# A change to a kernel

A Trainium2 kernel in raw Bass. Each change is traced through the code before it is run; then its result is given, and at the end why.

## The inputs

From the reference program:

~~~python
D_MODEL = 1024
BATCH = 1
SEQ = 1024
DEPTH = 1
DEC_BATCH = 8
DEC_SEQ = 4
PAST_LEN = 512
PAGE_SIZE = 128
CONV_W = D_MODEL // 4
POOL_W = D_MODEL // 4
N_HEADS = 8
HEAD_DIM = (D_MODEL - CONV_W - POOL_W) // N_HEADS
NSA_W = N_HEADS * HEAD_DIM
KV_HEADS = 2
GQA_GROUP = N_HEADS // KV_HEADS
KV_W = KV_HEADS * HEAD_DIM
CONV_WIDTH = 31
CONV_BUF = CONV_WIDTH - 1
POOL_WINDOWS = (2, 4, 8, 16)
POOL_GROUP_W = POOL_W // len(POOL_WINDOWS)
POOL_BUF = max(POOL_WINDOWS) - 1
CMP_STRIDE = 16
CMP_BLOCK = 2 * CMP_STRIDE
SLC_BLOCK = 64
SLC_TOPK = 16
WINDOW = 512
Q_BLOCK = 128
NUM_BUCKETS = 32
MAX_DISTANCE = 128
D_FF = -(-(8 * D_MODEL) // (3 * 256)) * 256
EPS = 1e-6
NEG = -1e30
FORCE = 1e4
OFF_POOL = 2 * CONV_W
OFF_Q = OFF_POOL + POOL_W
OFF_KV = OFF_Q + NSA_W
OFF_GATE = OFF_KV + 6 * KV_W
IN_W = OFF_GATE + 3 * N_HEADS
kernel_name = 'hybrid_conv_pool_nsa_decoder_step'
~~~

The reference program's inputs, by name, type and shape:

~~~text
x_prompt: float32 [1, 1024, 1024]
x_sample: float32 [8, 4, 1024]
cache_cmp_kv: float32 [1, 40, 128, 2, 2, 64]
cache_slc_kv: float32 [1, 40, 128, 2, 2, 64]
cache_win_kv: float32 [1, 8, 512, 2, 2, 64]
state_conv: float32 [1, 8, 30, 256]
state_pool: float32 [1, 8, 15, 256]
page_table: int32 [8, 4]
rel_bias: float32 [32, 8]
norm1: float32 [1, 1024]
w_in: float32 [1, 1024, 2072]
conv_dw: float32 [1, 31, 256]
conv_b: float32 [1, 256]
conv_ln_g: float32 [1, 256]
conv_ln_b: float32 [1, 256]
pool_w: float32 [1, 4, 64, 64]
pool_scale: float32 [1, 256]
cmp_pe_k: float32 [1, 32, 64]
cmp_wk: float32 [1, 32, 64, 64]
cmp_pe_v: float32 [1, 32, 64]
cmp_wv: float32 [1, 32, 64, 64]
w_out: float32 [1, 1024, 1024]
norm2: float32 [1, 1024]
w_gu: float32 [1, 1024, 5632]
w_down: float32 [1, 2816, 1024]
final_norm: float32 [1024]
~~~

## The kernel

This version passes the check below. Parts that the changes do not touch are left out, as marked.

~~~python
import math
from contextlib import ExitStack
import numpy as np
import concourse.bass as bass
from concourse import mybir
F32 = mybir.dt.float32
F32R = mybir.dt.float32r
I32 = mybir.dt.int32
ALU = mybir.AluOpType
ACT = mybir.ActivationFunctionType
AX = mybir.AxisListType.X
P = 128
D = 1024
T = 1024
NB, NS = 8, 4
TS = NB * NS
TT = T + TS
NT = T // P
KD = D // P
PAST, PAGE = 512, 128
NPG = PAST // PAGE
CONV_W, POOL_W, NH, HD, KVH = 256, 256, 8, 64, 2
GQ = NH // KVH
# ... lines 24 to 26 left out
STRIDE, CBLK, WINDOW = 16, 32, 512
NCMP = T // STRIDE - 1
# ... lines 29 to 31 left out
EPS, NEG = 1e-6, -1e30
OFF_POOL, OFF_Q = 2 * CONV_W, 2 * CONV_W + POOL_W
OFF_KV = OFF_Q + NH * HD
KVC = 6 * KVH * HD
KVG = KVC + 3 * NH
# ... lines 37 to 43 left out
NF = KF // FT
# ... lines 45 to 50 left out
C_ID, C_OH, C_MN, C_MW, C_MC = 0, 128, 416, 480, 484
C_GM, C_VA, C_IW, C_FX, C_SEL, C_END = 612, 636, 637, 639, 669, 925
# ... lines 53 to 58 stand in the diff
    big = e + (np.log(np.maximum(n, 1).astype(np.float32) / e) / math.log(MAXD / e) * (BUCKETS - e)).astype(np.int32)
    return np.where(n < e, n, np.minimum(big, BUCKETS - 1))
# ... lines 61 to 69 left out
def constants():
# ... lines 71 to 90 left out
        for br in range(3):
# ... lines 92 to 97 left out
    tri = np.where(np.arange(P)[:, None] >= np.arange(P)[None, :], NEG, 0).astype(np.float32)
# ... lines 99 to 101 left out
SJOBS = [(G, br) for G in range(2) for br in range(3)]
NSJ = len(SJOBS)
def s_width(j):
    return P if SJOBS[j][1] == 0 else PAST + TS
def s_groups(j):
# ... lines 107 to 139 stand in the diff
NZ = len(ZTILES) + GQ
EARLY_CP = 3
def turn_units():
    keys = [("cp", b, kv) for b in range(EARLY_CP) for kv in range(2)]
# ... lines 144 to 146 left out
    for j in range(-2, NSJ):
        if j + 2 < NSJ and SJOBS[j + 2][1] > 0:
            keys += [("kp", j + 2, b) for b in range(4)]
        if j >= 0:
            keys += [("P", j, k) for k in range(len(s_groups(j)))]
# ... lines 152 to 164 stand in the diff
        def sem(name):
            return ctx.enter_context(nc.semaphore(name))
        def sb(name, shape, at=ctx, dt=F32):
            return at.enter_context(nc.sbuf_tensor(name, shape, dt))
# ... lines 169 to 172 left out
        bank = [t[:, 512 * k:512 * k + 512] for t in (psA, psB, psC, psD) for k in range(2)]
        scores = [psA, psB]
        cpk = sb("cpk", [P, C_END])
        avg = sb("avg", [P, P])
        featT = sb("featT", [P, KD, TT])
# ... lines 178 to 183 stand in the diff
        posk = small[:, 37:39]
        sums = [small[:, 41:45], small[:, 45:49]]
        rec = [small[:, 49:53], small[:, 60:64]]
# ... lines 187 to 189 left out
        kvtok = sb("kvtok", [P, NT + 1, KVG], mid)
        qT = sb("qT", [P, GQ, TT], mid)
        keysT = sb("keysT", [P, 2, T], mid)
        knewT = sb("knewT", [P, 2, TS], mid)
        btab = sb("btab", [P, NH, 256], mid)
        ctab = sb("ctab", [P, NH, CMPN], mid)
        stab = sb("stab", [P, 320], mid)
        tri = sb("tri", [P, P], mid)
# ... lines 198 to 228 left out
        lastT = stin[0:32, :, :]
        early.close()
# ... lines 231 to 238 stand in the diff
        kcT = sb("kcT", [P, KC_N - 1], late)
        vcT = sb("vcT", [P, KC_N - 1], late)
        vctok = sb("vctok", [P, 3, P], late)
        probT = [probTb[:, k, :] for k in range(NPT)]
# ... lines 243 to 250 left out
        WP = (64, T, 5 * P)
        wide = sb("wide", [P, 2, GQ, WP[1]], late2)
        narrow = sb("narrow", [P, 2 * GQ * (WP[2] + WP[0])], late2)
        sprob = [narrow[:, WP[2] * k:WP[2] * k + WP[2]] for k in range(2)]
# ... lines 255 to 268 stand in the diff
            return pages[:, 4 * pj + b] if pj < 2 else \
                wide[:, pj - 2, b, :].rearrange("p (n c) -> p n c", n=NPG)
# ... lines 271 to 292 left out
        names = (
            "const_in table_in gain_in x_in0 x_in1 x_in2 x_in3 x_in4 x_in5 x_in6 x_in7 x_in8 state_in w_in0 w_in1 w_in2 kvw_in chan_in poolw_in "
            "tri_in table_mm table_ev fvec_ev fvec_out btab_in tsel_done prep "
            "sq_done ms_done rstd_done xn_done turn_x evac_xa evac_xd state_turn state_ev "
            "z_mm sig_done glu_done zc_done kv_mm kv_ev gates_done valid_done last_out "
# ... lines 298 to 304 stand in the diff
        s = {n: sem(n) for n in names}
        cpage = [sem(f"cmp_page{b}") for b in range(NB)]
        block = ctx.enter_context(nc.Block())
# ... lines 308 to 313 stand in the diff
            parts = []
            if at < T:
                n = min(w, T - at)
                parts.append((0, n, t[:, c, start + at:start + at + n]))
# ... lines 318 to 320 left out
        def half(w, par):
# ... lines 322 to 338 left out
        def _(sp):
# ... lines 340 to 411 left out
            sp.wait_ge(s["late_zero"], 2)
            def load_cmpw(q):
                kv, l0 = q // 4, 8 * (q % 4)
                if q >= 3:
                    sp.wait_ge(s["cmpw_used"], q - 2)
# ... lines 417 to 420 left out
            def load_pages(pj):
                G, br = pj // 2, 1 + pj % 2
                if pj == 2:
                    sp.wait_ge(s["cmpw_used"], 8)
                for b in range(4):
                    slot = page_slot(pj, b)
                    if pj < 2:
                        sp.wait_ge(s["turn_fill"], UNIT[("cp", 4 * pj + b, 1)] + 1)
# ... lines 429 to 437 left out
            load_pages(0)
            for q in range(3, 8):
# ... lines 440 to 453 stand in the diff
                slot = raw(m, m % 2)
                cols = slice(P * m, P * m + P)
                sp.dma_start(slot[:, 0:4, :], A["w_out"][0, 0:512, cols].rearrange("(k p) n -> p k n", p=P)
                             ).then_inc(s[f"raw_in{m % 2}"], 16)
                for g in range(KVH):
                    rows = 512 + GQ * HD * g
                    sp.dma_start(slot[HD * g:HD * g + HD, 4:8, :], A["w_out"][0, rows:rows + GQ * HD, cols].rearrange(
                        "(r d) n -> d r n", d=HD)).then_inc(s[f"raw_in{m % 2}"], 16)
# ... lines 462 to 473 left out
            sp.dma_start(gB[:, :], A["final_norm"][None, :].to_broadcast([P, D])).then_inc(s["gain3_in"], 16)
# ... lines 475 to 483 left out
        def _(pe):
# ... lines 485 to 538 left out
            for m in range(1, NZ):
# ... lines 540 to 548 left out
                if m == 7:
# ... lines 550 to 554 left out
                    for c in range(2):
                        turn_tile(bank[7][0:TS, P * c:P * c + P], newcols[:, c, :], P)
                        mm = turn_tile(bank[7][0:TS, 256 + P * c:256 + P * c + P], newcols[:, 2 + c, :], P)
                    mm.then_inc(s["last_turn"], 1)
            nturn = [0]
            def turn(key, parts, first=None):
                u = UNIT[key]
# ... lines 562 to 568 stand in the diff
                mm.then_inc(s["turn_fill"], 1)
# ... lines 570 to 572 left out
            def channel_mean(src, done):
                for n, (at, w) in enumerate(lnchunks):
                    for c in range(2):
                        mm = pe.matmul(bank[4 + n][:, 0:w], avg[:, :], src(c, at, w), start=(c == 0), stop=(c == 1))
                mm.then_inc(s[done], 1)
# ... lines 578 to 581 left out
            for i in range(NT + 1):
# ... lines 583 to 585 left out
                for hf in range(2):
                    for k in range(KD):
                        mm = pe.matmul(bank[2 * (i % 2) + hf][0:n, 0:hk], featT[:, k, P * i:P * i + n],
                                       kvw[:, k, hk * hf:hk * hf + hk], start=(k == 0), stop=(k == KD - 1))
                mm.then_inc(s["kv_mm"], 1)
# ... lines 591 to 663 left out
            def values(j, k):
# ... lines 665 to 668 left out
                pe.wait_ge(s["turn_drain"], UNIT[("P", j, k)] + 1)
                if br == 0:
                    mm = pe.matmul(o[:, 0:P], pt[:, 0:P], vctok[:, 1 + i, :], start=True, stop=True)
                else:
                    for b in range(4):
                        r = slice(32 * b, 32 * b + 32)
                        ob = o[r, P * br:P * br + P]
                        if k == 0:
                            slot = page_slot(2 * i + br - 1, b)
                            for x in range(NPG):
                                mm = pe.matmul(ob, pt[:, P * x + 32 * b:P * x + 32 * b + 32], slot[:, x, P:2 * P],
                                               start=(x == 0), stop=False)
                        else:
                            c = 256 * br + P
                            mm = pe.matmul(ob, pt[0:TS, 32 * b:32 * b + 32], kvtok[0:TS, NT, c:c + P],
                                           start=False, stop=True)
                mm.then_inc(s["probT_used"], 1)
            def turn_out(o):
                pe.wait_ge(s["out_done"], 1 + o)
                turn(("o", o), [(0, P, osmp[o])])
            pend = []
            for j in range(-2, NSJ):
# ... lines 691 to 694 left out
                pe.wait_ge(s["exp_done"], j + 1)
                for k, grp in enumerate(s_groups(j)):
# ... lines 697 to 699 left out
                    pend.append((j, k))
                if j == 3:
                    turn_out(0)
            values(*pend.pop())
# ... lines 704 to 748 stand in the diff
            p_values(*pend.pop())
            def unit_chunk(par, nk, mH, mL, n, ready):
                at, cw = chunks[n]
                for k in range(nk):
                    ready(n, k)
                    for wt, mv in ((wH, mH), (wH, mL), (wL, mH)):
                        mm = pe.matmul(bank[3 * par + n][:, 0:cw], wt[:, par, k, :], mv[:, k, at:at + cw],
                                       start=(k == 0 and mv is mH and wt is wH), stop=(k == nk - 1 and wt is wL))
                if n == 2:
                    mm.then_inc(s["unit_mm"], 1)
# ... lines 759 to 763 left out
            def turn_back(u0, srcT, m):
                for q in range(3):
# ... lines 766 to 768 left out
                    for x in range(3):
                        i = 3 * q + x
                        n = tile_rows(i)
                        mm = turn_tile(bank[6 + q0[0] % 2][0:n, P * x:P * x + P], srcT[:, P * i:P * i + n], P)
# ... lines 773 to 779 stand in the diff
                         lambda n, k: pe.wait_ge(s["mixL_done"], k + 1) if m == n == 0 else None)
# ... lines 781 to 807 left out
            def dn(f, w):
                last = not isinstance(f, int) or f < NF - 1
# ... lines 810 to 830 left out
        def _(sc_):
# ... lines 832 to 873 left out
            def drain(key, copies):
                u = UNIT[key]
                assert u == nturn[0]
                nturn[0] += 1
                sc_.wait_ge(s["turn_fill"], u + 1)
                for dst, srcfn in copies:
                    op = sc_.copy(dst, srcfn(bank[4 + u % 2]))
                op.then_inc(s["turn_drain"], 1)
# ... lines 882 to 914 left out
            for c in range(2):
                sc_.wait_ge(s["pool_mm"], c + 1)
                for n, (at, w) in enumerate(chunks):
                    op = sc_.activation(featT[:, 2 + c, at:at + w], bank[POOL_BANKS[c][n]][:, 0:w], ACT.Copy,
                                        scale=pscale[:, c:c + 1])
                op.then_inc(s["mix_done"], 1)
            sc_.activation(kvtok[:, 0:NT, KVC:KVG], kvtok[:, 0:NT, KVC:KVG], ACT.Sigmoid).then_inc(s["gates_done"], 1)
            sc_.activation(kvtok[0:TS, NT, KVC:KVG], kvtok[0:TS, NT, KVC:KVG], ACT.Sigmoid).then_inc(s["gates_done"], 1)
            for w in range(2):
                drain(("knew", w), [(knewT[:, w, :], lambda b: b[:, 0:TS])])
            for ty in range(4):
                for hf in range(2):
                    dst = (ckT[:, NB * PAST:], cvT[:, NB * PAST:], keysT[:, 0], keysT[:, 1])[ty]
                    drain(("kT", ty, hf), [(dst[:, 512 * hf:512 * hf + 512], lambda b: b)])
            for kv in range(2):
# ... lines 930 to 936 stand in the diff
                for b_ in range(4):
                    kb = KUNIT[("kp", j, b_)]
                    if kb >= 2:
                        sc_.wait_ge(s["keys_used"], kb - 1)
                    drain(("kp", j, b_), [(kpT[kb % 2], lambda b: b)])
            def drain_prob(j, k):
                pu = PUNIT[("P", j, k)]
                if pu >= NPT:
                    sc_.wait_ge(s["probT_used"], pu - NPT + 1)
                grp = s_groups(j)[k]
                n, w = grp[0][1], P * len(grp)
                drain(("P", j, k), [(probT[pu % NPT][0:n, 0:w], lambda b: b[0:n, 0:w])])
            def expo(j):
                G, br = SJOBS[j]
                sc_.wait_ge(s["score_in"], j + 1)
                if j >= 2:
                    sc_.wait_ge(s["turn_fill"], UNIT[("P", j - 2, len(s_groups(j - 2)) - 1)] + 1)
                sc_.activation(sprob[j % 2][:, 0:s_width(j)], scores[j % 2][:, 0:s_width(j)], ACT.Exp,
                               bias=nmax[:, j % 4:j % 4 + 1], accum_out=sums[G][:, br:br + 1]).then_inc(s["exp_done"], 1)
            def drain_out(o):
                copies = []
                for g in range(KVH):
                    gp = slice(HD * g, HD * g + HD)
# ... lines 960 to 962 left out
                drain(("o", o), copies)
            for j in range(-2, NSJ):
# ... lines 965 to 970 left out
                for k in range(len(s_groups(j))):
                    drain_prob(j, k)
                    if k == 0 and j + 1 < NSJ:
                        expo(j + 1)
                if j == 3:
# ... lines 976 to 1021 stand in the diff
                if at:
                    sc_.wait_ge(s["sq3"], at)
                sc_.activation(sqb2[base - 1][0:n, :], xt[0:n, i, :], ACT.Square, accum_out=stat[0:n, i:i + 1]
                               ).then_inc(s["sq3"], 1)
            sqb2 = [aH_sq, sqb]
# ... lines 1027 to 1033 stand in the diff
                    round_w(m + 1, (m + 1) % 2, KD)
                sc_.wait_ge(s["unit_mm"], m + 1)
# ... lines 1036 to 1052 left out
            def gu(f, w):
                par = gu_par[0] % 2
                gu_par[0] += 1
                for x in range(2 * FT):
# ... lines 1057 to 1060 left out
                    for n in range(3):
# ... lines 1062 to 1065 left out
                        else:
                            sc_.wait_ge(s["hid_done"], F * 3 + (n + 1))
                            at, cw = chunks[n]
                            sc_.copy(aH[:, par, x // 2, at:at + cw], hid[:, n, :]).then_inc(s["aH_done"], 1)
# ... lines 1070 to 1083 left out
        def _(dve):
# ... lines 1085 to 1173 left out
            dve.wait_ge(s["dve"], chain[0])
            dve.engine_nop().then_inc(s["conv_done"], 1)
# ... lines 1176 to 1186 left out
            for c in range(2):
                dve.tensor_tensor(yc[:, c, :], yc[:, c, :], ystd, ALU.mult).then_inc(s["norm_done"], 1)
# ... lines 1189 to 1202 left out
            dve.tensor_scalar(kvtok[:, 0, KVC:KVC + NH], kvtok[:, 0, KVC:KVC + NH], cpk[:, C_VA:C_VA + 1], None, ALU.mult
                              ).then_inc(s["valid_done"], 1)
            for kv, dst in ((0, kcT), (1, vcT)):
                dve.wait_ge(s["cmpw_used"], 4 * (kv + 1))
# ... lines 1207 to 1212 stand in the diff
            for G in range(2):
                link(dve.tensor_tensor(gjunk[:, 24 * G:24 * G + 24], bank[2 + G][:, 0:24], cpk[:, C_GM:C_GM + 24], ALU.mult))
                op = dve.tensor_reduce(sgate[:, 3 * G:3 * G + 3], gjunk[:, 24 * G:24 * G + 24].rearrange(
                    "p (a h) -> p a h", h=NH), AX, ALU.add)
            op.then_inc(s["gate_ev"], 1)
            dve.wait_ge(s["gate_ev"], 1)
            dve.wait_ge(s["btab_in"], 16)
            dve.wait_ge(s["tri_in"], 16)
            def biased_max(job, sc, w, adds):
                dve.wait_ge(s["score_mm"], job + 1)
                for at, tab in adds:
                    n = tab.free_size()
                    op = dve.tensor_tensor(sc[:, at:at + n], sc[:, at:at + n], tab, ALU.add)
                link(op)
                if job >= 4:
                    dve.wait_ge(s["exp_done"], job - 3)
                dve.tensor_reduce(nmax[:, job % 4:job % 4 + 1], sc[:, 0:w], AX, ALU.max, negate=True
                                  ).then_inc(s["score_in"], 1)
            def s_biased_max(j):
                G, br = SJOBS[j]
                if br == 0:
                    adds = [(0, stab[:, 192:320])]
                else:
                    adds = [(384, stab[:, 0:128]), (512, stab[:, 128 + 32 * G:160 + 32 * G])]
# ... lines 1237 to 1239 left out
            def finish(G):
                su, rc, o, dst = sums[G][:, 0:3], rec[G][:, 0:3], bank[6 + G], osmp[G]
                dve.wait_ge(s["exp_done"], 3 * G + 3)
                link(dve.reciprocal(rc, su))
                link(dve.tensor_tensor(rc, rc, sgate[:, 3 * G:3 * G + 3], ALU.mult))
                dve.wait_ge(s["probT_used"], PUNIT[("P", 3 * G + 2, 1)] + 1)
                link(dve.tensor_scalar(dst, o[:, 0:P], rc[:, 0:1], None, ALU.mult))
                link(dve.scalar_tensor_tensor(out=dst, in0=o[:, P:2 * P], scalar=rc[:, 1:2], in1=dst, op0=ALU.mult, op1=ALU.add))
                dve.scalar_tensor_tensor(out=dst, in0=o[:, 2 * P:3 * P], scalar=rc[:, 2:3], in1=dst, op0=ALU.mult,
                                         op1=ALU.add).then_inc(s["out_done"], 1)
# ... lines 1250 to 1253 left out
                    finish(0)
            finish(1)
# ... lines 1256 to 1298 stand in the diff
                cols = slice(P * m, P * m + P)
                for q in range(3):
# ... lines 1301 to 1374 left out
        def _(pool):
# ... lines 1376 to 1401 left out
            pool.dma_start(scratch.ap(), fvec[:, None, :].to_broadcast([NH, P, BAND])).then_inc(s["fvec_out"], 16)
# ... lines 1403 to 1418 left out
            for c in range(2):
# ... lines 1420 to 1423 left out
                if c == 0:
                    pool.tensor_tensor(b[hi, 3:], a[hi, 3:], a[hi, 1:-2], ALU.add).then_inc(s["pairsum"], 1)
# ... lines 1426 to 1432 left out
                else:
                    plink(pool.tensor_tensor(b[:, 3:], a[:, 3:], a[:, 1:-2], ALU.add))
                    plink(pool.tensor_tensor(a[:, 7:], b[:, 7:], b[:, 3:-4], ALU.add))
                    pool.tensor_tensor(b[hi, 15:], a[hi, 15:], a[hi, 7:-8], ALU.add).then_inc(s["pairsum"], 1)
            pool.wait_ge(s["pairsum"], 2)
# ... lines 1438 to 1443 stand in the diff
                gp = slice(HD * g, HD * g + HD)
                for G in range(2):
                    for b_ in range(4):
                        dst = qbd[gp, G, 32 * b_ + 16 * g:32 * b_ + 16 * g + 16].rearrange("p (r t) -> p r t", t=NS)
                        at = T + 16 * G + NS * b_
                        op = pool.tensor_copy(dst, qT[gp, :, at:at + NS])
            op.then_inc(s["qbd_done"], 1)
            pool.wait_ge(s["kv_ev"], NT + 1)
            for br, name in ((0, "cmp"), (1, "slc")):
                store(out[f"new_{name}_prompt"].rearrange("(i p) n -> p i n", p=P), kvtok[:, 0:NT, 256 * br:256 * br + 256])
                store(out[f"new_{name}_sample"], kvtok[0:TS, NT, 256 * br:256 * br + 256])
            store(out["new_win_prompt"].rearrange("(i p) n -> p i n", p=P), kvtok[:, NT - WINDOW // P:NT, 512:768])
# ... lines 1456 to 1484 stand in the diff
            pool.memset(yT[:, :, :], 0.0).then_inc(s["y_add"], 1)
            rstds("ms3", "rstd3", NT + 1)
STORES = 3 + 4 + 1 + NB
# ... lines 1488 to 1515 left out
~~~

## The check

Each version is built for the chip and then run in the instruction-level simulator with its race detector on. The run must end, and the outputs must be finite and agree with the reference within bounds. A version can fail by a data race, a semaphore race, a deadlock, NaN or inf, wrong values, a read of memory that it has not written, or a refusal by the build. The simulator fills memory that was never written with NaN and refuses most reads of bytes that still belong to an earlier tile. The race detector takes semaphore waits and drains, with what follows from them, as order. Queue order serves between TensorE's matmuls and transposes, except in the row-tile case below; on another engine it does not order a compute instruction's write after an earlier compute instruction's read, whatever the distance. It also counts as data races, when nothing orders them, two engines on one PSUM bank and 32-partition quadrant, reads included; two matmuls from different row tiles of one tiling mode into one bank and quadrant; and two Pool instructions in which different Q7 cores both read or both write the same 16 partitions, the cores being counted from each operand's start partition. A wait on an engine's compute instruction covers its earlier compute instructions. Most reads of SBUF or PSUM bytes last written under another tensor's name are refused, padding included.

## Change 1, to the kernel above

~~~diff
--- before.py
+++ after.py
@@ -53,6 +53,7 @@
 CMPN = 15
 KC_L = NB * PAST + TT
 KC_N = KC_L // STRIDE - 1
+QS_AT = 224000
 def bucket(n):
     n = np.asarray(n)
     e = BUCKETS // 2
@@ -107,33 +108,39 @@
     w = s_width(j)
     cols = [(c, min(P, w - c)) for c in range(0, w, P)]
     return [cols[k:k + 4] for k in range(0, len(cols), 4)]
-ORDER = [(0, 1), (0, 0), (0, 2), (1, 1), (1, 0), (1, 2)]
+BOTH = 2
+ORDER = [(0, 1), (0, 2), (BOTH, 0), (1, 1), (1, 2)]
+NORD = len(ORDER)
 GROUPS = [(i, g, br) for i in range(NT) for g, br in ORDER]
 NG = len(GROUPS)
 LAG = 3
-PSETS = 6
+PSETS = NORD
 def g_width(n):
     i, _, br = GROUPS[n]
     return 8 * i + 7 if br == 0 else P * (i + 1) if br == 1 else P * min(i + 1, 5)
 def g_tiles(n):
-    return [(c, min(P, g_width(n) - c)) for c in range(0, g_width(n), P)]
+    return [0] if GROUPS[n][2] == 0 else list(range(0, g_width(n), P))
+JOBS = [(n, r) for n in range(NG) for r in range(GQ if GROUPS[n][2] else 1)]
+JOB = {x: k for k, x in enumerate(JOBS)}
+NJ = len(JOBS)
+LASTJOB = {n: k for k, (n, _) in enumerate(JOBS)}
+DENSE = {n: k for k, n in enumerate([n for n in range(NG) if GROUPS[n][2]])}
 def steps():
     for n in range(NG + LAG):
         old = n - LAG
         tiles = g_tiles(old) if old >= 0 else []
         for r in range(GQ):
-            yield (n, r) if n < NG else None, [(old, x) for x in range(len(tiles)) if x * GQ // len(tiles) == r]
+            yield n, r, (n, r) in JOB, [(old, x) for x in range(len(tiles)) if x * GQ // len(tiles) == r]
 def score_places():
     places, last, at = [], [0] * 4, 0
-    for n in range(NG):
+    for k, (n, r) in enumerate(JOBS):
         wide = g_width(n) > 512
-        for r in range(GQ):
-            at += at % 2 if wide else 0
-            mine = [at % 4, at % 4 + 1] if wide else [at % 4]
-            places.append((at % 4, max(last[b] for b in mine)))
-            at += len(mine)
-            for b in mine:
-                last[b] = GQ * n + r + 1
+        at += at % 2 if wide else 0
+        mine = [at % 4, at % 4 + 1] if wide else [at % 4]
+        places.append((at % 4, max(last[b] for b in mine)))
+        at += len(mine)
+        for b in mine:
+            last[b] = k + 1
     return places
 PLACES = score_places()
 ZTILES = [CONV_W, 0, CONV_W + P, P, OFF_POOL, OFF_POOL + P]
@@ -152,13 +159,19 @@
             if j == 3:
                 keys.append(("o", 0))
     keys.append(("o", 1))
-    for _, tiles in steps():
+    for _, _, _, tiles in steps():
         keys += [("t",) + x for x in tiles]
     return {k: n for n, k in enumerate(keys)}
 UNIT = turn_units()
 PUNIT = {k: n for n, k in enumerate([k for k in UNIT if k[0] in "Pt"])}
 KUNIT = {k: n for n, k in enumerate([k for k in UNIT if k[0] == "kp"])}
 NPT = 3
+DRAIN_D = [k for k in UNIT if k[0] == "t" and PUNIT[k] % 3 == 2]
+DRAINED_D = {k: n + 1 for n, k in enumerate(DRAIN_D)}
+DRAINED_A = {k: n + 1 for n, k in enumerate([k for k in UNIT if k not in DRAINED_D])}
+KEY = list(UNIT)
+OUT_AFTER = {(i, g): max(u for k, u in PUNIT.items() if k[0] == "t" and GROUPS[k[1]] in ((i, BOTH, 0), (i, g, 2)))
+             for i in range(NT) for g in range(KVH)}
 def build(nc, A, out):
     ctx = ExitStack()
     with ctx:
@@ -178,6 +191,12 @@
         gB = sb("gB", [P, D])
         small = sb("small", [P, 64])
         nmax = sb("nmax", [P, 4])
+        qS = nc.alloc_sbuf_tensor_at("qS", [P, KVH, GQ, P], F32R, offset=QS_AT)
+        kcBD = nc.alloc_sbuf_tensor_at("kcBD", [P, P], F32, offset=QS_AT + 4096)
+        small2 = nc.alloc_sbuf_tensor_at("small2", [P, 64], F32, offset=QS_AT + 4096 + 512)
+        psums = [small2[:, 4 * k:4 * k + 4] for k in range(4)]
+        precs = [small2[:, 16 + 4 * k:20 + 4 * k] for k in range(4)]
+        cmax, csum, crec = small2[:, 32:40], small2[:, 40:48], small2[:, 48:56]
         mhalf, epsc = small[:, 0:1], small[:, 1:2]
         stat, ms, rstd = small[:, 2:11], small[:, 11:20], small[:, 20:29]
         convb, lng, lnb, pscale = (small[:, 29 + 2 * k:31 + 2 * k] for k in range(4))
@@ -231,8 +250,7 @@
         late = ExitStack()
         split = ExitStack()
         kH = sb("kH", [P, 2, KVH, T], split, F32R)
-        kL = sb("kL", [P, 2, T], split, F32R)
-        qS = sb("qS", [P, 2, KVH, GQ, P], split, F32R)
+        kL = sb("kL", [P, 2, KVH, T], split, F32R)
         split.close()
         pages = sb("pages", [P, 8, NPG, 256], late)
         probTb = sb("probTb", [P, NPT, 512], late)
@@ -255,14 +273,18 @@
         kpT = [narrow[:, 2 * WP[2] + 512 * k:2 * WP[2] + 512 * k + 512] for k in range(2)]
         osmp = [narrow[:, 2 * WP[2] + 1024 + P * k:2 * WP[2] + 1024 + P * k + P] for k in range(2)]
         gjunk = narrow[:, 2 * WP[2] + 1280:2 * WP[2] + 1328]
+        pcmp = narrow[:, 2 * GQ * WP[2]:2 * GQ * WP[2] + GQ * P].rearrange("p (r g n) -> p r g n", r=GQ, g=KVH)
+        vcBD = vctok[:, 0, :]
         def prob(n, r):
             _, k, br = GROUPS[n]
             if br == 1:
                 return wide[:, k, r, :]
-            at = (0 if br == 2 else 2 * GQ * WP[2]) + (GQ * k + r) * WP[br]
+            at = (GQ * k + r) * WP[br]
             return narrow[:, at:at + WP[br]]
         def p_scores(n, r):
-            b, w = PLACES[GQ * n + r][0], g_width(n)
+            b, w = PLACES[JOB[n, r]][0], g_width(n)
+            if GROUPS[n][2] == 0:
+                return bank[b]
             at = 512 * (b % 2) if w <= 512 else 512 - w // 2
             return scores[b // 2][:, at:at + w]
         def page_slot(pj, b):
@@ -298,7 +320,7 @@
             "dve pool pairsum pool_d conv_done mean_mm yc_done sq2_done var_mm std_done norm_done "
             "mix_done pool_mm newcols_done last_turn last_ev stores pzero "
             "late_zero turn_fill turn_drain page_in0 page_in1 page_in2 page_in3 cmpw_in0 cmpw_in1 cmpw_in2 cmpw_used cmp_ev posr_in "
-            "gate_mm gate_ev qbd_done score_mm score_in exp_done probT_used keys_used out_done rec_done scaled o_ev tile_split "
+            "gate_mm gate_ev qbd_done score_mm score_in exp_done sum_read cmp_scaled turn_drain_d probT_used keys_used out_done rec_done scaled o_ev k_split q_split prob_zero "
             "x2_in mixH_done mixL_done raw_in0 raw_in1 wH_done wL_done unit_mm back_ev back_turn x_add "
             "sq3 ms3 rstd3 xn3 turn3 evac3a evac3d silu_done hid_done aH_done aL_done y_add gain2_in gain3_in "
             "y_done y_out").split()
@@ -308,6 +330,11 @@
         chunks = [(NCH * n, NCH) for n in range(3)]
         lnchunks = [(0, 512), (512, 512), (T, TS)]
         POOL_BANKS = ((0, 1, 2), (3, 6, 7))
+        def wait_drained(eng, key):
+            if key in DRAINED_D:
+                eng.wait_ge(s["turn_drain_d"], DRAINED_D[key])
+            else:
+                eng.wait_ge(s["turn_drain"], DRAINED_A[key])
         def smp(t, L, ext, lo, n):
             return t[:, L:].rearrange("p (b g) -> p b g", g=ext)[:, :, lo:lo + n]
         def ext_cols(t, c, at, w, start, ext, lo):
@@ -440,14 +467,14 @@
                 load_cmpw(q)
             for pj in range(1, 4):
                 load_pages(pj)
-            sp.wait_ge(s["score_mm"], NSJ + GQ * NG)
+            sp.wait_ge(s["score_mm"], NSJ + NJ)
             def raw(w, par):
                 if not (isinstance(w, int) and w < 2):
                     sp.wait_ge(s["wL_done"], w - 1)
                 return wraw[:, par]
             for m in range(KD):
                 if m == 2:
-                    sp.wait_ge(s["o_ev"], NT)
+                    sp.wait_ge(s["o_ev"], 2 * NT)
                     for i in range(NT + 1):
                         load_x(xt[:, i, :], i).then_inc(s["x2_in"], 16)
                     sp.dma_start(gB[:, :], A["norm2"].to_broadcast([P, D])).then_inc(s["gain2_in"], 16)
@@ -562,7 +589,7 @@
                 assert u == nturn[0]
                 nturn[0] += 1
                 if u >= 2:
-                    pe.wait_ge(s["turn_drain"], u - 1)
+                    wait_drained(pe, KEY[u - 2])
                 for at, n, srcap in parts:
                     m = srcap.free_size()
                     mm = turn_tile(bank[4 + u % 2][0:m, at:at + n], srcap, n)
@@ -704,45 +731,51 @@
             turn_out(1)
             def p_score(n, r):
                 i, g, br = GROUPS[n]
-                pe.wait_ge(s["exp_done"], NSJ + PLACES[GQ * n + r][1])
-                sc, w, gp = p_scores(n, r), g_width(n), slice(HD * g, HD * g + HD)
+                pe.wait_ge(s["exp_done"], NSJ + PLACES[JOB[n, r]][1])
+                sc, w = p_scores(n, r), g_width(n)
                 if br == 0:
-                    mm = pe.matmul(sc[:, 0:w], qT[gp, r, P * i:P * i + P], kcT[gp, NB * 32:NB * 32 + w], start=True, stop=True)
+                    for q in range(GQ):
+                        mm = pe.matmul(sc[:, P * q:P * q + P], qT[:, q, P * i:P * i + P], kcBD[:, :], start=True, stop=True)
                 else:
-                    if n % 6 == 0 and r == 0:
-                        pe.wait_ge(s["tile_split"], i + 1)
+                    if br == 1 and r == 0:
+                        pe.wait_ge(s["k_split"], i + 1)
+                        pe.wait_ge(s["q_split"], 2 * i + g + 1)
                     k0 = 0 if br == 1 else P * (i + 1) - w
                     half_w = w if w <= 512 else w // 2
                     for c in range(0, w, half_w):
                         cols = slice(k0 + c, k0 + c + half_w)
-                        pe.matmul(sc[:, c:c + half_w], qS[:, i % 2, g, r, :], kH[:, br - 1, g, cols], start=True, stop=False)
-                        mm = pe.matmul(sc[:, c:c + half_w], qS[gp, i % 2, g, r, :], kL[gp, br - 1, cols],
-                                       start=False, stop=True)
+                        pe.matmul(sc[:, c:c + half_w], qS[:, g, r, :], kH[:, br - 1, g, cols], start=True, stop=False)
+                        mm = pe.matmul(sc[:, c:c + half_w], qS[:, g, r, :], kL[:, br - 1, g, cols], start=False, stop=True)
                 mm.then_inc(s["score_mm"], 1)
             def p_values(n, x):
                 i, g, br = GROUPS[n]
-                c, m = g_tiles(n)[x]
-                pe.wait_ge(s["turn_drain"], UNIT[("t", n, x)] + 1)
-                mine = [k for k, (h, _) in enumerate(ORDER) if h == g]
-                if x == 0 and n % 6 == 0 and i >= 2:
-                    pe.wait_ge(s["o_ev"], i - 1)
+                pt = probT[PUNIT[("t", n, x)] % NPT]
+                wait_drained(pe, ("t", n, x))
+                if x == 0 and i >= 1:
+                    if br == 1 and g == 0:
+                        pe.wait_ge(s["o_ev"], 2 * i - 1)
+                    elif br == 0:
+                        pe.wait_ge(s["o_ev"], 2 * i)
                 if br == 0:
-                    v = vctok[0:m, 0, HD * g:HD * g + HD]
+                    pe.matmul(bank[6], vcBD, pt, start=False, stop=True)
+                    mm = pe.matmul(bank[7], vcBD, pt, start=True, stop=False)
                 else:
-                    kt = c // P if br == 1 else i + 1 - g_width(n) // P + c // P
-                    vc = 256 * br + P + HD * g
-                    v = kvtok[:, kt, vc:vc + HD]
-                mm = pe.matmul(bank[6 + i % 2][HD * g:HD * g + HD, :], v, probT[PUNIT[("t", n, x)] % NPT][0:m, :],
-                               start=(x == 0 and mine[0] == n % 6), stop=(x == len(g_tiles(n)) - 1 and mine[-1] == n % 6))
+                    kt = x if br == 1 else i + 1 - g_width(n) // P + x
+                    vc = 256 * br + P
+                    mm = pe.matmul(bank[6 + g], kvtok[:, kt, vc:vc + P], pt, start=(br == 1 and g == 0 and x == 0),
+                                   stop=(br == 2 and g == 1 and x == len(g_tiles(n)) - 1))
                 mm.then_inc(s["probT_used"], 1)
-            for scored, tiles in steps():
+            for m, r, scored, tiles in steps():
                 if scored:
-                    p_score(*scored)
+                    p_score(m, r)
                 for n, x in tiles:
-                    if x == 0:
-                        pe.wait_ge(s["scaled"], GQ * (n + 1))
-                    c, m = g_tiles(n)[x]
-                    turn(("t", n, x), [(P * r, P, prob(n, r)[:, c:c + m]) for r in range(GQ)])
+                    if n in DENSE:
+                        if x == 0:
+                            pe.wait_ge(s["scaled"], GQ * (DENSE[n] + 1))
+                        turn(("t", n, x), [(P * r, P, prob(n, r)[:, P * x:P * x + P]) for r in range(GQ)])
+                    else:
+                        pe.wait_ge(s["cmp_scaled"], GROUPS[n][0] + 1)
+                        turn(("t", n, x), [(P * r, P, pcmp[:, r].rearrange("p g n -> p (g n)")) for r in range(GQ)])
                     if pend:
                         p_values(*pend.pop())
                     pend.append((n, x))
@@ -773,7 +806,7 @@
                     q0[0] += 1
                     mm.then_inc(s["back_turn"], 1)
             q0 = [0]
-            pe.wait_ge(s["exp_done"], NSJ + GQ * NG)
+            pe.wait_ge(s["exp_done"], NSJ + NJ)
             for m in range(KD + 1):
                 if m < KD:
                     unit(m, m % 2, KD, fH, fL, lambda n: pe.wait_ge(s["back_ev"], m - 1) if m >= 2 and n == 0 else None,
@@ -930,7 +963,9 @@
                 drain(("pe", kv), [((cvT if kv else ckT)[:, KC_L - 32:KC_L], lambda b: b[:, 0:32])])
             for b_ in range(EARLY_CP, NB):
                 drain_pages(b_)
-            drain(("vc", 0), [(vctok[0:NCMP, 0, :], lambda b: b[0:NCMP, 0:P])])
+            sc_.wait_ge(s["late_zero"], 2)
+            drain(("vc", 0), [(vcBD[HD * g:HD * g + NCMP, HD * g:HD * g + HD], lambda b, g=g: b[0:NCMP, HD * g:HD * g + HD])
+                              for g in range(KVH)])
             for G in range(2):
                 drain(("vc", 1 + G), [(vctok[:, 1 + G, :], lambda b: b[:, 0:P])])
             def drain_keys(j):
@@ -976,46 +1011,56 @@
                     drain_out(0)
             drain_out(1)
             def p_exp(n, r):
-                job = NSJ + GQ * n + r
+                job = NSJ + JOB[n, r]
                 w = g_width(n)
                 sc_.wait_ge(s["score_in"], job + 1)
                 if n >= PSETS:
                     old = n - PSETS
                     sc_.wait_ge(s["turn_fill"], UNIT[("t", old, len(g_tiles(old)) - 1)] + 1)
-                if r == 0 and n >= 2:
-                    sc_.wait_ge(s["rec_done"], n - 1)
-                elif r == 0:
+                elif n == 0 and r == 0:
                     sc_.wait_ge(s["out_done"], 2)
+                if n not in DENSE:
+                    if n < PSETS:
+                        sc_.wait_ge(s["prob_zero"], 1)
+                    sc_.activation(pcmp[:, :, :, 0:w].rearrange("p r g n -> p (r g) n"),
+                                   p_scores(n, r).rearrange("p (x n) -> p x n", n=HD)[:, :, 0:w], ACT.Exp
+                                   ).then_inc(s["exp_done"], 1)
+                    return
+                q = DENSE[n]
+                if r == 0 and q >= 4:
+                    sc_.wait_ge(s["sum_read"], q - 3)
                 sc_.activation(prob(n, r)[:, 0:w], p_scores(n, r)[:, 0:w], ACT.Exp,
-                               bias=nmax[:, job % 4:job % 4 + 1], accum_out=sums[n % 2][:, r:r + 1]).then_inc(s["exp_done"], 1)
-            def out_tile(i):
-                last = [k for k in PUNIT if k[0] == "t" and GROUPS[k[1]][0] == i][-1]
-                sc_.wait_ge(s["probT_used"], PUNIT[last] + 1)
-                sc_.copy(featT[:, 4:8, P * i:P * i + P], bank[6 + i % 2].rearrange("p (r t) -> p r t", r=GQ)
+                               bias=nmax[:, job % 4:job % 4 + 1], accum_out=psums[q % 4][:, r:r + 1]).then_inc(s["exp_done"], 1)
+            def out_half(i, g):
+                gp = slice(HD * g, HD * g + HD)
+                sc_.wait_ge(s["probT_used"], OUT_AFTER[i, g] + 1)
+                sc_.copy(featT[gp, 4:8, P * i:P * i + P], bank[6 + g][gp, :].rearrange("p (r t) -> p r t", r=GQ)
                          ).then_inc(s["o_ev"], 1)
             def round_w(w, par, nk):
                 sc_.wait_ge(s[f"raw_in{par}"], half(w, par) * 48 + 48)
                 if not (isinstance(w, int) and w < 2):
                     sc_.wait_ge(s["unit_mm"], w - 1)
                 sc_.copy(wH[:, par, 0:nk, :], wraw[:, par, 0:nk, :]).then_inc(s["wH_done"], 1)
-            late_exp, done_tile = None, 0
-            for scored, tiles in steps():
+            late_exp = None
+            for m, r, scored, tiles in steps():
                 if late_exp:
                     p_exp(*late_exp)
-                late_exp = scored
+                late_exp = (m, r) if scored else None
                 for n, x in tiles:
-                    i = GROUPS[n][0]
                     if (n, x) == (NG - 2, 0):
                         for w in range(2):
                             round_w(w, w, KD)
-                    if i > done_tile and (x >= 1 or n != 6 * i):
-                        out_tile(done_tile)
-                        done_tile += 1
-                    pu = PUNIT[("t", n, x)]
-                    m = g_tiles(n)[x][1]
-                    sc_.wait_ge(s["probT_used"], pu - NPT + 1)
-                    drain(("t", n, x), [(probT[pu % NPT][0:m, :], lambda b: b[0:m, :])])
-            out_tile(NT - 1)
+                    key = ("t", n, x)
+                    pu = PUNIT[key]
+                    if key not in DRAINED_D:
+                        sc_.wait_ge(s["probT_used"], pu - NPT + 1)
+                        drain(key, [(probT[pu % NPT], lambda b: b)])
+                    else:
+                        nturn[0] += 1
+                    for o, last in OUT_AFTER.items():
+                        if last == pu - 1:
+                            out_half(*o)
+            out_half(NT - 1, 1)
             def square(base, i):
                 n = tile_rows(i)
                 at = (NT + 1) * (base - 1) + i
@@ -1027,7 +1072,7 @@
             sc_.wait_ge(s["stores"], 16 * STORES)
             for k in range(KD):
                 if k == 4:
-                    sc_.wait_ge(s["o_ev"], NT)
+                    sc_.wait_ge(s["o_ev"], 2 * NT)
                 sc_.copy(fH[:, k, :], featT[:, k, :]).then_inc(s["mixH_done"], 1)
             for m in range(KD):
                 if m >= 1:
@@ -1207,6 +1252,11 @@
                 if kv == 0:
                     dve.wait_ge(s["late_zero"], 2)
                 link(dve.tensor_copy(posk[:, kv:kv + 1], bank[kv][:, KC_N - 1:KC_N]))
+                if kv == 0:
+                    for g in range(KVH):
+                        gp = slice(HD * g, HD * g + HD)
+                        dve.tensor_scalar(kcBD[gp, HD * g:HD * g + NCMP], bank[kv][gp, NB * 32:NB * 32 + NCMP],
+                                          posk[gp, kv:kv + 1], None, ALU.add)
                 dve.tensor_scalar(dst[:, :], bank[kv][:, 0:KC_N - 1], posk[:, kv:kv + 1], None, ALU.add
                                   ).then_inc(s["cmp_ev"], 1)
             dve.wait_ge(s["gate_mm"], 1)
@@ -1256,43 +1306,71 @@
             def p_biased_max(n, r):
                 i, g, br = GROUPS[n]
                 w, h = g_width(n), GQ * g + r
-                if br == 0:
-                    m = min(w, CMPN)
-                    adds = [(w - m, ctab[:, h, CMPN - m:])]
-                else:
-                    m = min(w, 256)
-                    adds = [(w - m, btab[:, h, 256 - m:])]
-                    if br == 2 and i >= 4:
-                        adds.append((0, tri[:, :]))
-                biased_max(NSJ + GQ * n + r, p_scores(n, r), w, adds)
-            def scale(n, r):
+                m = min(w, 256)
+                adds = [(w - m, btab[:, h, 256 - m:])]
+                if br == 2 and i >= 4:
+                    adds.append((0, tri[:, :]))
+                biased_max(NSJ + JOB[n, r], p_scores(n, r), w, adds)
+            def c_center(n):
+                w = g_width(n)
+                m = min(w, CMPN)
+                sc = p_scores(n, 0).rearrange("p (r g n) -> p r g n", r=GQ, g=KVH)
+                flat = p_scores(n, 0).rearrange("p (x n) -> p x n", n=HD)[:, :, 0:w]
+                dve.wait_ge(s["score_mm"], NSJ + JOB[n, 0] + 1)
+                for g in range(KVH):
+                    op = dve.tensor_tensor(sc[:, :, g, w - m:w], sc[:, :, g, w - m:w], ctab[:, GQ * g:GQ * g + GQ, CMPN - m:],
+                                           ALU.add)
+                link2(op)
+                link2(dve.tensor_reduce(cmax, flat, AX, ALU.max, negate=True))
+                dve.tensor_tensor(flat, flat, cmax[:, :, None].to_broadcast([P, 2 * GQ, w]), ALU.add).then_inc(s["score_in"], 1)
+            def c_scale(n):
+                i, w = GROUPS[n][0], g_width(n)
+                flat = pcmp[:, :, :, 0:w].rearrange("p r g n -> p (r g) n")
+                dve.wait_ge(s["exp_done"], NSJ + LASTJOB[n] + 1)
+                link2(dve.tensor_reduce(csum, flat, AX, ALU.add))
+                link2(dve.reciprocal(crec, csum))
+                gate = kvtok[:, i, KVC:KVC + NH].rearrange("p (g r) -> p r g", g=KVH)
+                rg = crec.rearrange("p (r g) -> p r g", g=KVH)
+                link2(dve.tensor_tensor(rg, rg, gate, ALU.mult))
+                dve.tensor_tensor(flat, flat, crec[:, :, None].to_broadcast([P, 2 * GQ, w]), ALU.mult
+                                  ).then_inc(s["cmp_scaled"], 1)
+            def weigh(n):
                 i, g, br = GROUPS[n]
-                rc = rec[n % 2]
-                if r == 0:
-                    dve.wait_ge(s["exp_done"], NSJ + GQ * (n + 1))
-                    chain[0] += 1
-                    dve.reciprocal(rc, sums[n % 2]).then_inc(s["rec_done"], 1)
-                    dve.wait_ge(s["rec_done"], n + 1)
-                    c = KVC + NH * br + GQ * g
-                    link2(dve.tensor_tensor(rc, rc, kvtok[:, i, c:c + GQ], ALU.mult))
-                w = g_width(n)
-                p = prob(n, r)[:, 0:w]
-                dve.tensor_scalar(p, p, rc[:, r:r + 1], None, ALU.mult).then_inc(s["scaled"], 1)
+                q = DENSE[n]
+                rc = precs[q % 4]
+                dve.wait_ge(s["exp_done"], NSJ + LASTJOB[n] + 1)
+                if q >= 4:
+                    dve.wait_ge(s["scaled"], GQ * (q - 3))
+                dve.reciprocal(rc, psums[q % 4]).then_inc(s["sum_read"], 1)
+                dve.wait_ge(s["sum_read"], q + 1)
+                c = KVC + NH * br + GQ * g
+                dve.tensor_tensor(rc, rc, kvtok[:, i, c:c + GQ], ALU.mult).then_inc(s["rec_done"], 1)
+            def turn_copy(key):
+                pu = PUNIT[key]
+                dve.wait_ge(s["turn_fill"], UNIT[key] + 1)
+                dve.wait_ge(s["probT_used"], pu - NPT + 1)
+                dve.tensor_copy(probT[pu % NPT], bank[4 + UNIT[key] % 2]).then_inc(s["turn_drain_d"], 1)
             def link2(op):
+                chain[0] += 1
                 op.then_inc(s["dve"], 1)
                 dve.wait_ge(s["dve"], chain[0])
             def rest_w(w, par, nk):
                 dve.wait_ge(s["wH_done"], w + 1)
                 dve.tensor_tensor(wL[:, par, 0:nk, :], wraw[:, par, 0:nk, :], wH[:, par, 0:nk, :].bitcast(F32), ALU.subtract
                                   ).then_inc(s["wL_done"], 1)
-            for scored, _ in steps():
-                if scored:
-                    p_biased_max(*scored)
-                    n, r = scored
-                if scored and n >= 1:
-                    scale(n - 1, r)
-            for r in range(GQ):
-                scale(NG - 1, r)
+            for m, r, scored, tiles in steps():
+                if scored and m in DENSE:
+                    p_biased_max(m, r)
+                elif scored:
+                    c_center(m)
+                if r == 2 and 1 <= m <= NG:
+                    if m - 1 in DENSE:
+                        weigh(m - 1)
+                    else:
+                        c_scale(m - 1)
+                for n, x in tiles:
+                    if ("t", n, x) in DRAINED_D:
+                        turn_copy(("t", n, x))
             for w in range(2):
                 rest_w(w, w, KD)
             def add_back(u0, m, par):
@@ -1438,6 +1516,8 @@
             pool.memset(qbd[:, :, :], 0.0).then_inc(s["late_zero"], 1)
             pool.wait_ge(s["kv_mm"], NT + 1)
             pool.wait_ge(s["pool_mm"], 2)
+            pool.memset(kcBD[:, :], 0.0)
+            pool.memset(vcBD, 0.0)
             pool.memset(cmpw[:, :, :, :], 0.0).then_inc(s["late_zero"], 1)
             pool.wait_ge(s["late_zero"], 2)
             for g in range(KVH):
@@ -1456,29 +1536,55 @@
             for b_ in range(NB):
                 store(out["new_win_sample"][b_, WINDOW - NS:], kvtok[NS * b_:NS * b_ + NS, NT, 512:768])
             assert nst[0] == STORES
+            pool.wait_ge(s["qbd_done"], 1)
+            pool.wait_ge(s["cmpw_used"], 8)
+            pool.memset(pcmp, 0.0).then_inc(s["prob_zero"], 1)
             pool.wait_ge(s["probT_used"], PUNIT[("P", 2, 1)] + 1)
-            pool.wait_ge(s["turn_drain"], UNIT[("kT", 3, 1)] + 1)
+            wait_drained(pool, ("kT", 3, 1))
             count = [step[0]]
             def in_turn(op):
                 count[0] += 1
                 op.then_inc(s["pool"], 1)
                 pool.wait_ge(s["pool"], count[0])
-            for i in range(NT):
+            def split_keys(i):
+                cols = slice(P * i, P * i + P)
                 for g in range(KVH):
                     gp, other = slice(HD * g, HD * g + HD), slice(HD * (1 - g), HD * (1 - g) + HD)
-                    cols = slice(P * i, P * i + P)
                     in_turn(pool.tensor_copy(kH[gp, :, g, cols], keysT[gp, :, cols]))
                     in_turn(pool.tensor_copy(kH[other, :, g, cols], keysT[gp, :, cols]))
-                    in_turn(pool.tensor_tensor(kL[gp, :, cols], keysT[gp, :, cols], kH[gp, :, g, cols].bitcast(F32),
-                                               ALU.subtract))
-                if i >= 2:
-                    pool.wait_ge(s["score_mm"], NSJ + GQ * 6 * (i - 1))
                 for g in range(KVH):
                     gp, other = slice(HD * g, HD * g + HD), slice(HD * (1 - g), HD * (1 - g) + HD)
-                    q = qT[gp, :, P * i:P * i + P]
-                    in_turn(pool.tensor_copy(qS[gp, i % 2, g, :, :], q))
-                    in_turn(pool.tensor_tensor(qS[other, i % 2, g, :, :], q, qS[gp, i % 2, g, :, :].bitcast(F32), ALU.subtract))
-                pool.engine_nop().then_inc(s["tile_split"], 1)
+                    for half in (gp, other):
+                        op = pool.tensor_tensor(kL[half, :, g, cols], keysT[gp, :, cols], kH[gp, :, g, cols].bitcast(F32),
+                                                ALU.subtract)
+                        in_turn(op)
+                pool.engine_nop().then_inc(s["k_split"], 1)
+            def split_queries(i, g):
+                gp, other = slice(HD * g, HD * g + HD), slice(HD * (1 - g), HD * (1 - g) + HD)
+                q = qT[gp, :, P * i:P * i + P]
+                if i:
+                    pool.wait_ge(s["score_mm"], NSJ + LASTJOB[GROUPS.index((i - 1, g, 2))] + 1)
+                in_turn(pool.tensor_copy(qS[gp, g, :, :], q))
+                in_turn(pool.tensor_tensor(qS[other, g, :, :], q, qS[gp, g, :, :].bitcast(F32), ALU.subtract))
+                pool.engine_nop().then_inc(s["q_split"], 1)
+            split_keys(0)
+            split_queries(0, 0)
+            split_queries(0, 1)
+            for n, (i, g, br) in enumerate(GROUPS):
+                if n in DENSE:
+                    q, w = DENSE[n], g_width(n)
+                    pool.wait_ge(s["rec_done"], q + 1)
+                    for r in range(GQ):
+                        p = prob(n, r)[:, 0:w]
+                        pool.tensor_scalar(p, p, precs[q % 4][:, r:r + 1], None, ALU.mult).then_inc(s["scaled"], 1)
+                    pool.wait_ge(s["scaled"], GQ * (q + 1))
+                if (g, br) == (0, 1) and i + 1 < NT:
+                    split_keys(i + 1)
+                elif (g, br) == (0, 2):
+                    if i + 1 < NT:
+                        split_queries(i + 1, 0)
+                elif (g, br) == (1, 2) and i + 1 < NT:
+                    split_queries(i + 1, 1)
             rstds("ms3", "rstd3", 0)
             pool.wait_ge(s["mixL_done"], KD)
             pool.wait_ge(s["sq3"], NT + 1)
~~~

### Trace

1. Hunks in order.
 - QS_AT=224000 is added.
 - ORDER becomes five groups per tile, with one cmp group serving both kv heads. JOBS, PLACES, DENSE and OUT_AFTER follow, and DRAIN_D gives every third t-unit to DVE.
 - qS, kcBD and small2 sit at fixed offsets. kL gains a KVH axis and qS leaves `split`.
 - pcmp is a view of narrow, and vcBD of vctok slot 0.
 - New semaphores: sum_read, cmp_scaled, turn_drain_d, k_split, q_split, prob_zero.
 - SP waits use NJ and 2*NT.
 - PE: turn waits, p_score, p_values and the loop.
 - ACT: the vc drain, p_exp, out_half and the loop.
 - DVE: kcBD write, c_center, c_scale, weigh, turn_copy.
 - Pool: memsets, split_keys, split_queries, scaling.

2. Space. Old split was kH 16 KiB + kL 8 + qS 8 = 32 KiB. The new one is 16 + 16, again the 32 KiB of `pages`. Fixed block: 224000 + 4096 + 512 + 256 = 228864, below 229376 (224 KiB). The Trainium skill's SBUF page puts about 208 KiB as usable after a 16 KiB descriptor scratch; the printed lines do not show where that scratch or the stack top lies. No printed tensor is seen to overlap; this stays a risk of build or overlap.

3. pcmp view: 2*4*640 = 5120, length 512, ending at 5632 = 8*(640+64), narrow's exact size. sprob, kpT, osmp and gjunk end at 2608, and dense window probs end at 5120. No overlap. Memory beneath: `pool.wait_ge(s["cmpw_used"], 8)` precedes the memset, the same wait SP uses before loading pages into wide. What narrow covers is in left-out lines.

4. kcBD. Pool memsets kcBD and vcBD, then cmpw with `then_inc(s["late_zero"], 1)`. DVE waits late_zero 2 before writing kcBD; ACT waits it before the vc drain. The wait covers earlier Pool work. Columns 256..318 of bank[0] lie within KC_N-1=320. PE reads kcBD after exp_done, which follows later DVE score_in increments, so it is ordered.

5. Cmp scoring. Four matmuls write 128 columns each of one bank, all start=True. Each clears bits over the bank but not data, and nothing accumulates. Column P*q+64*g+n matches c_center's r, g, n view. Widths are 7 (i=0), 39 (i=4), 63 (i=7). ctab slice at i=0: m=7, `CMPN - m`=8, shape [P,4,7] on both sides. Each instruction has one PSUM input. Maxima are linked before the subtract.

6. Is stale pcmp data transposed? Width only grows, columns at and above w are zeroed, and the first exp (n=2) waits prob_zero. Later exps wait turn_fill of group n-5, the same view one tile earlier. vcBD rows 63 and 127 stay zero. Closed.

7. Accumulation in banks 6 and 7. Bank 6: group (0,1) x=0 has start=True, (0,2) adds, cmp adds. Bank 7: cmp has start=True, then (1,1) and (1,2) add. Rows of the other head are garbage, but out_half copies only gp.
 - Tile 1 bank 6: wait o_ev 1, given by out_half(0,0). Bank 7: wait o_ev 2, given by out_half(0,1).
 - Tile 7: waits 13 and 14.
 - out_half(i,0) waits the cmp unit's probT_used, on the bank 7 matmul issued after the bank 6 one. MATMULs complete in program order, per the Trainium skill's TensorE page.
 - Groups (1,1) and (1,2) do not touch bank 6 while ACT reads it.

8. Transposes. Bank 4+u%2: PE waits `wait_drained(pe, KEY[u - 2])`, whichever engine drains. DRAINED_A ranks equal ACT's count, since ACT drains in UNIT order and bumps nturn for DVE's. probT slot 2 goes to DVE; it waits probT_used pu-2, hence PE's read of pu-3. All non-t units precede t units, so the kT wait keeps its old value.

9. Sums. psums slot q%4: ACT waits sum_read q-3 before refilling at q>=4. precs: DVE waits scaled 4*(q-3) before rewriting. For q=4 that is 4, Pool's q=0 group. Pool waits rec_done q+1, after DVE waited exp_done of the group's last job. nmax slot job%4 waits exp_done job-3; cmp jobs bump both counters, so numbering holds. Is cmax rewritten after an unordered read? c_scale's exp_done wait follows the score_in of that reading instruction. crec: the next tile's exp needs turn_fill, which needed cmp_scaled. Closed.

10. link2 now bumps chain itself; the printed callers no longer bump it separately. Callers in left-out lines cannot be judged.

11. Split operands. q_split counts run (0,0), (0,1), (1,0), ... ; PE waits 2i+g+1, matching. split_queries(i,g) waits score_mm of (i-1,g,2)'s last job, PE's final read of that qS half. kH holds key-high in both halves, kL key-low in both. Thus qS·kH + qS·kL = (qh+ql)(kh+kl), complete. Pool instructions with shifted cores are each followed by in_turn's wait, and scaling ends with a scaled wait. Pages' last read is behind `PUNIT[("P", 2, 1)] + 1`.

12. Deadlock, middle step m=20 (tile 4, group (0,1)). PE needs k_split 5 and q_split 9, from Pool after n=15 and n=16. Those need weigh at steps 16 and 17, r=2. DVE has by then only used scores PE issued earlier. At r=2, weigh(19) needs the exps of group 19, which ACT issues by step (20,0). PE turns group 17, whose weigh came at step 18.
 - out_half waits probT_used of pu-1 while ACT has handled pu; PE issues p_values(pu-1) right after turn(pu), and DVE's copy of pu-1 needs neither.
 - Last: m=40 gives weigh(39), and step 42 turns group 39. No cycle.

13. Reuse of prob over sprob and osmp: ACT waits out_done 2 at n=0, and its own drain_out(1) followed PE's osmp transposes. Tail: SP and PE use NSJ+NJ; fH copying waits o_ev 16, equal to the 16 out_half calls. Banks 4 and 5 are free by mixL_done, which DVE raises after its last turn_copy.

14. Forecast. No fault followed from the printed lines. The riskiest new access in the dataflow is PE's restart of bank 7 by the cmp group, closed by `pe.wait_ge(s["o_ev"], 2 * i)`. The remaining doubt is the fixed block at 224000 and the unseen memory under vctok and narrow. A pass is expected.

Verdict before the run: it passes the check (chance of passing: 71 in 100).

### Result

The version passed the check. It also gave the right result on a Trainium2 chip.

## Why change 1 passed

A near version failed with a data race:

~~~text
RaceCondition: Serialization hazard (Pool instruction with Q7 core 4 reading SBUF partitions 64-79 then Pool instruction with Q7 core 0 reading SBUF partitions 64-79): the earlier instruction is Pool instruction #145 and engine Pool is only synchronized with Pool instructions through #137 when the current instruction issues; two Q7 cores both reading, or both writing, the same 16 SBUF partitions at the same time can corrupt data and hang the Pool engine (seen on trn2 hardware). Make the Pool engine wait for the earlier instruction's completion before it issues the current one.
Earlier instruction:
[cut]
~~~

From that version to this one:

~~~diff
--- before.py
+++ after.py
@@ -1578,4 +1578,5 @@
                         p = prob(n, r)[:, 0:w]
                         pool.tensor_scalar(p, p, precs[q % 4][:, r:r + 1], None, ALU.mult).then_inc(s["scaled"], 1)
+                    pool.wait_ge(s["scaled"], GQ * (q + 1))
                 if (g, br) == (0, 1) and i + 1 < NT:
                     split_keys(i + 1)
~~~

The place most easily broken is Pool work whose operands start at different partitions. In the scaling, `prob(n, r)` starts at partition 0, so core 4 reads partitions 64-79. When g is 1, `split_queries` has `gp = slice(HD * g, HD * g + HD)`, partitions 64-127, and its first copy reads `qT[gp, ...]`, so core 0 reads 64-79.

`in_turn` waits only after its own operation, and the `score_mm` wait before that copy follows PE, not the scaling just issued. The protecting line is `pool.wait_ge(s["scaled"], GQ * (q + 1))`, directly after the four `tensor_scalar` instructions.

The near version lacks only that line. Its message names core 4 then core 0, both reading 64-79, and Pool synchronized only through #137 when #145 is outstanding. The message, as cut here, does not show the operations; the pair is likely a scaling after group (1, 2) and the first copy of `split_queries(i + 1, 1)`. `split_keys` and `split_queries(i + 1, 0)` open with an operation starting at partition 0, whose wait covers the earlier scalings.

The rule comes from the message. The Trainium skill's GPSIMD page agrees that consecutive Pool instructions do not hold the Q7 cores together.

The trace in hindsight. The forecast was right. The deciding step is 11: "scaling ends with a scaled wait" names the very line the near version lacks. It works out no partitions, and step 14 ranks bank 7 as the riskiest access instead.

Step 12 is false at "PE turns group 17, whose weigh came at step 18". Group 17 is tile 3, (BOTH, 0), which is not in `DENSE`, so step 18 runs `c_scale(17)` and PE waits `cmp_scaled` 4. The absence of a cycle still holds.

Steps 2, 3 and 10 leaned on left-out lines. So did step 13, in saying that DVE raises `mixL_done`. The pass settles step 2's doubt about the block at `QS_AT` and step 14's about the memory under vctok and narrow.

To carry over. When Pool work that starts at partition 0 is placed before Pool work that starts at partition 64, and both read or both write the same 16 partitions, check for a wait on the earlier work's completion, or an explicit drain, between them, even if both only read; a wait after the later instruction, or on PE progress that has not itself waited for that work, does not supply it.
